# A change to a kernel

A Trainium2 kernel in Tile. Each change is traced through the code before it is run; then its result is given, and at the end why.

## The inputs

From the reference program:

~~~python
D_MODEL = 1024
BATCH = 1
SEQ = 256
DEPTH = 2
N_MIXERS = 2
N_HEADS = 16
HEAD_DIM = D_MODEL // N_HEADS
MOBA_BLOCK = 256
MOBA_TOPK = 3
Q_CHUNK = 32
ROPE_THETA = 10000.0
CONV_WIDTH = 3
D_FF = 2816
RMS_EPS = 1e-6
NEG_INF = -1e30
N_CONV_LAYERS = (DEPTH + 1) // 2
N_ATTN_LAYERS = DEPTH // 2
kernel_name = "hybrid_shortconv_moba_convffn"
_drawn_inputs = setup_inputs
def setup_inputs(seed: int = 0) -> dict:
    key = jax.random.key(seed)
    ks = jax.random.split(key, 16)
    D = D_MODEL
    f32 = jnp.float32
    def nrm(k, shape, scale):
        return jax.random.normal(k, shape, dtype=f32) * scale
    return {
        "x": nrm(ks[0], (BATCH, SEQ, D), 1.0),
        "mix_norm": 1.0 + nrm(ks[1], (DEPTH, D), 0.02),
        "sc_w_in": nrm(ks[2], (N_CONV_LAYERS, D, 3 * D), D ** -0.5),
        "sc_w_conv": nrm(ks[3], (N_CONV_LAYERS, CONV_WIDTH, D), CONV_WIDTH ** -0.5),
        "sc_w_out": nrm(ks[4], (N_CONV_LAYERS, D, D), D ** -0.5),
        "moba_w_qkv": nrm(ks[5], (N_ATTN_LAYERS, D, 3 * D), D ** -0.5),
        "moba_w_o": nrm(ks[6], (N_ATTN_LAYERS, D, D), D ** -0.5),
        "ffn_norm": 1.0 + nrm(ks[7], (DEPTH, D), 0.02),
        "ffn_w_up": nrm(ks[8], (DEPTH, D, 2 * D_FF), D ** -0.5),
        "ffn_w_conv": nrm(ks[9], (DEPTH, CONV_WIDTH, 2 * D_FF), CONV_WIDTH ** -0.5),
        "ffn_w_down": nrm(ks[10], (DEPTH, D_FF, D), D_FF ** -0.5),
        "final_norm": 1.0 + nrm(ks[11], (D,), 0.02),
    }
def setup_inputs(seed=0):
    import zlib
    import numpy as np
    out = dict(_drawn_inputs(seed))
    spreads = {}
    factors = {'ffn_norm': 3.469, 'final_norm': 2.827}
    for name, (base, spread) in spreads.items():
        noise = np.random.default_rng([zlib.crc32(name.encode()), seed]).standard_normal(out[name].shape)
        drawn = base * np.exp(spread * noise) if base else spread * noise
        out[name] = __import__('jax').numpy.asarray(drawn.astype(out[name].dtype))
    for name, factor in factors.items():
        out[name] = (out[name] * factor).astype(out[name].dtype)
    return out
~~~

## The kernel

This version passes the check below.

~~~python
from contextlib import ExitStack
import numpy as np
import concourse.bass as bass
import concourse.tile as tile
from concourse import mybir
from concourse._compat import with_exitstack
F32 = mybir.dt.float32
F32R = mybir.dt.float32r
AF = mybir.ActivationFunctionType
ALU = mybir.AluOpType
P = 128
D = 1024
T = 256
DFF = 2816
NH = 16
HD = 64
ND = D // P
NF = DFF // P
EPS = 1e-6
NEG = -1e30
U = 1024
U0 = 3 * 2 * P
LAG_MIX = 3
LAG_FFN = 4
NG = 5
LOADS = 4
SPLITS = 6
NBIG = 14
NT = 10
NPS = 7
WARM = 13
def weight_plan():
    plan = [("first", q) for q in range(4)]
    for j in range(ND):
        if j:
            plan += [("in", 0, 1, j), ("in", 0, 2, j), ("in", 0, 0, j)]
        if j >= LAG_MIX:
            plan.append(("out", 0, j - LAG_MIX))
    plan += [("out", 0, j) for j in range(ND - LAG_MIX, ND)]
    for layer in range(2):
        if layer == 1:
            plan += [("v", h, c) for h in range(2) for c in range(4)]
            for p in range(ND):
                plan += [("q", p), ("k", p)]
            plan += [("o", p) for p in range(ND)]
        for j in range(NF):
            plan += [("up", layer, 0, j), ("up", layer, 1, j)]
            if j >= LAG_FFN:
                plan.append(("down", layer, j - LAG_FFN))
        plan += [("down", layer, j) for j in range(NF - LAG_FFN, NF)]
    return plan
PLAN = weight_plan()
INDEX = {k: i for i, k in enumerate(PLAN)}
NU = len(PLAN)
WIDTH = [U0 if k[0] == "first" else U for k in PLAN]
CHUNKS = [[0], [1], [2], [3], [4]]
while CHUNKS[-1][-1] + 1 < NU:
    _s = CHUNKS[-1][-1] + 1
    CHUNKS.append(list(range(_s, min(_s + 2, NU))))
CHUNK_OF = {u: (c, sum(WIDTH[v] for v in us if v < u)) for c, us in enumerate(CHUNKS) for u in us}
CHUNK_WIDTH = [sum(WIDTH[u] for u in us) for us in CHUNKS]
CHUNK_START = [P * sum(CHUNK_WIDTH[:c]) for c in range(len(CHUNKS))]
class InOrder:
    def __init__(self, tc, engine):
        self.tc, self.engine, self.last = tc, engine, None
    def __getattr__(self, name):
        f = getattr(self.engine, name)
        def call(*args, **kw):
            r = f(*args, **kw)
            if self.last is not None:
                self.tc.add_manual_dep(
                    r.ins,
                    self.last.name,
                    mybir.DependencyInfo(
                        mybir.DependencyClass.NoSync, mybir.DependencyReason.DATA
                    ),
                    reason="issue order",
                )
            self.last = r.ins
            return r
        return call
@with_exitstack
def trunk(ctx: ExitStack, tc: tile.TileContext, x, wall, gains, small, ropes, masks, out):
    nc = tc.nc
    V, S, G, E = (InOrder(tc, e) for e in (nc.vector, nc.scalar, nc.gpsimd, nc.tensor))
    cp = ctx.enter_context(tc.tile_pool(name="cp", bufs=1))
    wp = ctx.enter_context(tc.tile_pool(name="wp", bufs=LOADS))
    ap_ = ctx.enter_context(tc.tile_pool(name="act", bufs=2))
    pp = ctx.enter_context(tc.tile_pool(name="pp", bufs=4, space=bass.MemoryType.PSUM))
    xt = [cp.tile([P, 2, T], F32, name=f"xt{i}") for i in range(4)]
    gn_c = cp.tile([P, NG * ND], F32, name="gn_c")
    sm = cp.tile([P, 3 * ND + 2 * 3 * 2 * NF], F32, name="sm")
    rope_c = cp.tile([P, 4, T], F32, name="rope_c")
    mk = cp.tile([P, P + T + 2], F32, name="mk")
    ones = cp.tile([P, P], F32, name="ones")
    def gain(i, m):
        return gn_c[:, i * ND + m : i * ND + m + 1]
    def mix_tap(t, j):
        o = t * ND + j
        return sm[:, o : o + 1]
    def ffn_tap(layer, t, half, j):
        o = 3 * ND + ((layer * 3 + t) * 2 + half) * NF + j
        return sm[:, o : o + 1]
    state = {"dma": 0, "split": 0}
    raw, hi, lo = {}, {}, {}
    def load_chunk():
        c = state["dma"]
        state["dma"] += 1
        w = CHUNK_WIDTH[c]
        raw[c] = wp.tile([P, w], F32, name=f"raw{c}", tag="raw", bufs=LOADS)
        s = CHUNK_START[c]
        nc.sync.dma_start(raw[c], wall[s : s + P * w].rearrange("(p f) -> p f", p=P))
    def split_next():
        u = state["split"]
        if u >= NU:
            return
        state["split"] += 1
        c, o = CHUNK_OF[u]
        while state["dma"] <= min(c + LOADS - 1, len(CHUNKS) - 1):
            load_chunk()
        w = WIDTH[u]
        src = raw[c][:, o : o + w]
        hi[u] = wp.tile([P, w], F32R, name=f"hi{u}", tag="hi", bufs=SPLITS)
        lo[u] = wp.tile([P, w], F32R, name=f"lo{u}", tag="lo", bufs=SPLITS)
        S.activation(hi[u], src, AF.Copy)
        V.tensor_sub(lo[u], src, hi[u].bitcast(F32))
    def unit(key):
        u = INDEX[key]
        while state["split"] <= u:
            split_next()
        return hi[u], lo[u]
    tasks = []
    def spawn(*gens):
        tasks.extend(gens)
    def slot(splits=1):
        for _ in range(splits):
            split_next()
        for g in sorted(tasks, key=lambda g: g.__name__ != "rotate"):
            if next(g, StopIteration) is StopIteration:
                tasks.remove(g)
    def bank(name, tag="b"):
        return pp.tile([P, 2, T], F32, name=name, tag=tag, bufs=4)
    class Norm:
        def __init__(self):
            self.xh, self.xl, self.acc = [None] * ND, [None] * ND, None
    def xslice(m):
        return xt[m // 2][:, m % 2, :]
    def square(i, pair, nm, engine=None):
        sq = ap_.tile([P, 2, T], F32, name=f"sq{i}_{pair}", tag="big", bufs=NBIG)
        if engine is None:
            S.activation(sq, xt[pair], AF.Square)
        else:
            engine.tensor_mul(sq, xt[pair], xt[pair])
        if pair == 0:
            nm.acc = sq
        else:
            acc = ap_.tile([P, 2, T], F32, name=f"acc{i}_{pair}", tag="big", bufs=NBIG)
            G.tensor_add(acc, nm.acc, sq)
            nm.acc = acc
    def scaled(i, pair, nm):
        for m in (2 * pair, 2 * pair + 1):
            xh = ap_.tile([P, T], F32R, name=f"xh{i}_{m}", tag=f"xh{m}", bufs=1)
            xl = ap_.tile([P, T], F32R, name=f"xl{i}_{m}", tag=f"xl{m}", bufs=1)
            S.activation(xh, xslice(m), AF.Copy, scale=gain(i, m))
            V.scalar_tensor_tensor(
                xl, xslice(m), gain(i, m), xh.bitcast(F32), op0=ALU.mult, op1=ALU.subtract
            )
            nm.xh[m], nm.xl[m] = xh, xl
    def prep(i, pair, nm):
        scaled(i, pair, nm)
        if pair:
            square(i, pair - 1, nm)
        if pair == 3:
            square(i, pair, nm)
            split_next()
            split_next()
    def table(func):
        t = ap_.tile([P, 1], F32, name="table", tag="table", bufs=1)
        S.activation(t, ones[:, 0:1], func)
    def finish_norm(i, nm, squared=False, cols=False, tag="b"):
        ps = bank(f"ss{i}", tag=tag)
        total = half_tile(f"total{i}")
        G.tensor_add(total, nm.acc[:, 0, :], nm.acc[:, 1, :])
        E.matmul(ps[:, 0, :], ones, total, start=True, stop=True)
        if cols:
            for t in range(2):
                E.matmul(
                    ps[:, 1, t : t + 1],
                    total[:, t * P : (t + 1) * P],
                    ones[:, 0:1],
                    start=False,
                    stop=True,
                    skip_group_check=True,
                )
        n = T + 2 if cols else T
        rms = ap_.tile([P, T + 2], F32, name=f"rms{i}", tag="rms", bufs=1)
        ss = ps.rearrange("p a t -> p (a t)")[:, :n]
        mean = ap_.tile([P, T + 2], F32, name=f"mean{i}", tag="mean", bufs=1)
        V.tensor_scalar(mean[:, :n], ss, 1.0 / D, EPS, op0=ALU.mult, op1=ALU.add)
        S.activation(rms[:, :n], mean[:, :n], AF.Sqrt)
        nm.r = ap_.tile([P, T + 2], F32, name=f"rstd{i}", tag="rstd", bufs=2)
        V.reciprocal(nm.r[:, :n], rms[:, :n])
        if squared:
            nm.r2 = ap_.tile([P, T], F32, name=f"rstd2{i}", tag="rstd2", bufs=1)
            V.tensor_mul(nm.r2, nm.r[:, :T], nm.r[:, :T])
    def passes(dst, w, a, start, stop):
        wh, wl = w
        ah, al = a
        kw = {"skip_group_check": True}
        E.matmul(dst, wh, ah, start=start, stop=False, **kw)
        E.matmul(dst, wh, al, start=False, stop=False, **kw)
        E.matmul(dst, wl, ah, start=False, stop=stop, **kw)
    def project(dst, w, nm, ks=range(ND), start=True):
        wh, wl = w
        for k in ks:
            s = slice(k * P, (k + 1) * P)
            passes(
                dst, (wh[:, s], wl[:, s]), (nm.xh[k], nm.xl[k]), start=start and k == 0, stop=k == ND - 1
            )
    class Accum:
        def __init__(self, name):
            self.b = [bank(f"{name}{i}", tag="a") for i in range(4)]
        def add(self, key, a, first, last, ms=range(ND)):
            wh, wl = unit(key)
            for m in ms:
                s = slice(m * P, (m + 1) * P)
                passes(
                    self.b[m // 2][:, m % 2, :],
                    (wh[:, s], wl[:, s]),
                    a,
                    start=first and m % 2 == 0,
                    stop=last,
                )
        def finish(self, keys, parts, then):
            for pair in range(4):
                for m in (2 * pair, 2 * pair + 1):
                    for n, (key, a) in enumerate(zip(keys, parts)):
                        self.add(key, a, False, n == len(keys) - 1, [m])
                V.tensor_add(xt[pair], xt[pair], self.b[pair])
                if pair:
                    then(pair - 1)
            then(3)
    def split_act(h, l, v):
        S.activation(h, v, AF.Copy)
        V.tensor_sub(l, v, h.bitcast(F32))
    def half_tile(name):
        return ap_.tile([P, T], F32, name=name, tag="t", bufs=NT)
    def pair_tile(name):
        return ap_.tile([P, 2, T], F32, name=name, tag="big", bufs=NBIG)
    def split_tiles(name):
        return tuple(
            ap_.tile([P, T], F32R, name=name + c, tag="ps" + c, bufs=NPS) for c in "hl"
        )
    def taps(y, src, w):
        S.activation(y, src, AF.Copy, scale=w(2))
        V.scalar_tensor_tensor(y[:, 1:], src[:, : T - 1], w(1), y[:, 1:], op0=ALU.mult, op1=ALU.add)
        V.scalar_tensor_tensor(y[:, 2:], src[:, : T - 2], w(0), y[:, 2:], op0=ALU.mult, op1=ALU.add)
    V.memset(ones, 1.0)
    nc.sync.dma_start(gn_c, gains)
    for i in range(4):
        nc.sync.dma_start(xt[i], x[:, 2 * i : 2 * i + 2, :])
        load_chunk()
    nc.sync.dma_start(sm, small)
    ident = mk[:, 0:P]
    causal1 = mk[:, P : P + T]
    causal0 = causal1[:, P:T]
    hmask = [mk[:, P + T + h : P + T + h + 1] for h in range(2)]
    table(AF.Sqrt)
    busy = bank("busy", tag="a")
    for _ in range(WARM):
        E.matmul(busy[:, 0, :P], ones, ones, start=True, stop=True)
    nm = Norm()
    ys = {}
    def mix_cv(j, cv_ps, out_y):
        cn, cv, y = (half_tile(f"{n}{j}") for n in ("cn", "cv", "y"))
        V.tensor_mul(cn, cv_ps[:, 0, :], nm0.r2)
        V.tensor_mul(cv, cv_ps[:, 1, :], cn)
        yield
        taps(y, cv, lambda t: mix_tap(t, j))
        G.tensor_mul(y, y, nm0.r[:, :T])
        out_y.append(y)
    def mix_b(j, b_ps, in_y):
        yield
        yb = half_tile(f"yb{j}")
        V.tensor_mul(yb, b_ps[:, 0, :], in_y[0])
        yield
        ys[j] = split_tiles(f"ys{j}")
        split_act(*ys[j], yb)
    nm0 = nm
    cv_ps, b_ps = bank("cv0"), bank("b0")
    dsts = (cv_ps[:, 0, :], cv_ps[:, 1, :], b_ps[:, 0, :])
    for q in range(4):
        scaled(0, q, nm)
        square(0, q, nm, G)
        wh, wl = unit(("first", q))
        for k2 in range(2):
            for i, dst in enumerate(dsts):
                s = slice((2 * i + k2) * P, (2 * i + k2 + 1) * P)
                k = 2 * q + k2
                passes(
                    dst, (wh[:, s], wl[:, s]), (nm.xh[k], nm.xl[k]), start=k == 0 and i != 1, stop=k == 7
                )
    for q in range(3):
        split_next()
    nc.sync.dma_start(rope_c, ropes)
    nc.sync.dma_start(mk, masks)
    box0, cv0_ps, b0_ps = [], cv_ps, b_ps
    for j in range(1, ND):
        cv_ps, b_ps, box = bank(f"cv{j}"), bank(f"b{j}"), []
        project(cv_ps[:, 0, :], unit(("in", 0, 1, j)), nm)
        if j == 1:
            finish_norm(0, nm, squared=True, tag="a")
            spawn(mix_cv(0, cv0_ps, box0), mix_b(0, b0_ps, box0))
            slot(0)
            split_next()
        else:
            slot(1 + (j == 2))
        project(cv_ps[:, 1, :], unit(("in", 0, 2, j)), nm, start=False)
        spawn(mix_cv(j, cv_ps, box))
        slot()
        project(b_ps[:, 0, :], unit(("in", 0, 0, j)), nm)
        spawn(mix_b(j, b_ps, box))
        slot()
        if j >= LAG_MIX:
            if j == LAG_MIX:
                acc = Accum("mo")
            acc.add(("out", 0, j - LAG_MIX), ys[j - LAG_MIX], j == LAG_MIX, False)
            slot()
    for j in range(ND - LAG_MIX, ND - 2):
        acc.add(("out", 0, j), ys[j], False, False)
        slot()
    while tasks:
        slot(0)
    nm = Norm()
    acc.finish(
        [("out", 0, j) for j in (ND - 2, ND - 1)],
        [ys[j] for j in (ND - 2, ND - 1)],
        lambda pair: prep(1, pair, nm),
    )
    def ffn(layer, nm, i, then):
        acc, ps = Accum(f"fo{layer}"), {}
        gus = {}
        def whole(j):
            gn, y = pair_tile(f"gn{layer}_{j}"), pair_tile(f"gy{layer}_{j}")
            s, p = half_tile(f"s{layer}_{j}"), half_tile(f"p{layer}_{j}")
            V.tensor_mul(gn, gus[j], nm.r[:, None, :T].to_broadcast([P, 2, T]))
            yield
            for h in range(2):
                taps(y[:, h, :], gn[:, h, :], lambda t: ffn_tap(layer, t, h, j))
            yield
            S.activation(s, y[:, 0, :], AF.Silu)
            V.tensor_mul(p, s, y[:, 1, :])
            yield
            ps[j] = split_tiles(f"ps{layer}_{j}")
            split_act(*ps[j], p)
        for j in range(NF):
            gu = gus[j] = bank(f"gu{layer}_{j}")
            wg, wu = unit(("up", layer, 0, j)), unit(("up", layer, 1, j))
            if j == 0:
                for ks in ((0, 1), (2, 3), (4, 5), (6, 7)):
                    project(gu[:, 0, :], wg, nm, ks)
                    project(gu[:, 1, :], wu, nm, ks, start=False)
                slot()
                slot()
            else:
                project(gu[:, 0, :], wg, nm)
                if j == 1:
                    finish_norm(i, nm)
                    table(AF.Silu)
                    spawn(whole(0))
                slot()
                project(gu[:, 1, :], wu, nm, start=False)
                spawn(whole(j))
                slot()
            if j >= LAG_FFN:
                acc.add(("down", layer, j - LAG_FFN), ps[j - LAG_FFN], j == LAG_FFN, False)
                slot()
        for j in range(NF - LAG_FFN, NF - 2):
            acc.add(("down", layer, j), ps[j], False, False)
            slot()
        while tasks:
            slot(0)
        table(AF.Sqrt)
        acc.finish(
            [("down", layer, j) for j in (NF - 2, NF - 1)],
            [ps[j] for j in (NF - 2, NF - 1)],
            then,
        )
    nm2 = Norm()
    ffn(0, nm, 1, lambda pair: prep(2, pair, nm2))
    nm = nm2
    vz = [cp.tile([P, NH, P], F32, name=f"vz{t}") for t in range(2)]
    rope = cp.tile([P, 4, T], F32, name="rope")
    for t in range(2):
        G.memset(vz[t], 0.0)
    def evac_v(half, vps):
        for t in range(2):
            src = vps[t].rearrange("p a t -> p (a t)").rearrange("p (h d) -> p h d", d=HD)
            for e in range(2):
                S.activation(
                    vz[t][:, half * 8 + e : half * 8 + 8 : 2, e * HD : (e + 1) * HD],
                    src[:, e::2, :],
                    AF.Copy,
                    scale=nm.r[:, T + t : T + t + 1],
                )
            yield
    def scale_rope():
        for i in range(4):
            G.tensor_mul(rope[:, i, :], rope_c[:, i, :], nm.r[:, :T])
            yield
    for half in range(2):
        vps = [bank(f"v{half}_{t}") for t in range(2)]
        for c in range(4):
            wh, wl = unit(("v", half, c))
            for k2 in range(2):
                k = 2 * c + k2
                s = slice(k2 * 512, (k2 + 1) * 512)
                for t in range(2):
                    ts_ = slice(t * P, (t + 1) * P)
                    dst = vps[t].rearrange("p a t -> p (a t)")
                    kw = {"skip_group_check": True}
                    E.matmul(dst, nm.xh[k][:, ts_], wh[:, s], start=k == 0, stop=False, **kw)
                    E.matmul(dst, nm.xl[k][:, ts_], wh[:, s], start=False, stop=False, **kw)
                    E.matmul(dst, nm.xh[k][:, ts_], wl[:, s], start=False, stop=k == 7, **kw)
            if half == 0 and c == 3:
                finish_norm(2, nm, cols=True)
                spawn(scale_rope())
            if c == 3:
                spawn(evac_v(half, vps))
            slot()
            if c == 3 and half == 0:
                table(AF.Exp)
    os_, qs, prs, pts = {}, {}, {}, {}
    def rotate(p, ps):
        rot, t1, qk, kz = (pair_tile(f"{n}{p}") for n in ("rot", "t1", "qk", "kz"))
        S.activation(rot[0:64], ps[64:128], AF.Copy)
        S.activation(rot[64:128], ps[0:64], AF.Copy)
        V.tensor_mul(t1, ps, rope[:, 0:2, :])
        G.tensor_mul(rot, rot, rope[:, 2:4, :])
        yield
        V.tensor_add(qk, t1, rot)
        for h in range(2):
            S.activation(kz[:, h, :], qk[:, 1, :], AF.Copy, scale=hmask[h])
        qs[p] = (qk[:, 0, :], kz)
    def scores(p):
        q, kz = qs.pop(p)
        s0 = bank(f"s0_{p}", tag="a" if p < ND - 3 else "b")
        s1 = bank(f"s1_{p}", tag="a" if p < ND - 3 else "b")
        E.matmul(s0[:, :, :P], q[:, 0:P], kz[:, :, :P], start=True, stop=True)
        E.matmul(s1, q[:, P:T], kz, start=True, stop=True)
        spawn(softmax(p, s0, s1))
    def softmax(p, s0, s1):
        sm0, sm1 = pair_tile(f"sm0_{p}"), pair_tile(f"sm1_{p}")
        mx, nmx, sums, inv = (
            ap_.tile([P, 4], F32, name=f"{n}{p}", tag=n) for n in ("mx", "nmx", "sums", "inv")
        )
        parts = [
            (2 * h + t, src[:, h, :n], dst[:, h, :n], msk)
            for h in range(2)
            for t, (src, dst, msk, n) in enumerate(((s0, sm0, causal0, P), (s1, sm1, causal1, T)))
        ]
        for c, src, dst, msk in parts:
            V.tensor_tensor_reduce(
                dst, src, msk, op0=ALU.add, op1=ALU.max, scale=1.0, scalar=-3.0e38,
                accum_out=mx[:, c : c + 1],
            )
        V.tensor_scalar(nmx, mx, -1.0, None, op0=ALU.mult)
        yield
        for c, _, dst, _ in parts:
            S.activation(dst, dst, AF.Exp, bias=nmx[:, c : c + 1], accum_out=sums[:, c : c + 1])
        yield
        V.reciprocal(inv, sums)
        for c, _, dst, _ in parts:
            V.tensor_scalar(dst, dst, inv[:, c : c + 1], None, op0=ALU.mult)
        prs[p] = (sm0, sm1)
    def transpose(p):
        sm0, sm1 = prs.pop(p)
        pts[p] = []
        for h in range(2):
            pt = bank(f"pt{p}_{h}", tag="a" if p < ND - 3 else "b").rearrange("p a t -> p (a t)")
            E.transpose(pt[:, 0:P], sm0[:, h, 0:P], ident)
            E.transpose(pt[:, P:T], sm1[:, h, 0:P], ident)
            E.transpose(pt[:, T : T + P], sm1[:, h, P:T], ident)
            sb = pair_tile(f"ptsb{p}_{h}").rearrange("p a t -> p (a t)")[:, : T + P]
            if h == 0:
                S.activation(sb, pt[:, : T + P], AF.Copy)
            else:
                V.tensor_copy(sb, pt[:, : T + P])
            pts[p].append(sb)
    def values(p):
        pt = pts.pop(p)
        o = bank(f"o{p}")
        kw = {"skip_group_check": True}
        for h in range(2):
            v0, v1 = vz[0][:, 2 * p + h, :], vz[1][:, 2 * p + h, :]
            E.matmul(o[:, 0, :], v0, pt[h][:, 0:T], start=h == 0, stop=False, **kw)
            E.matmul(o[:, 0, P:T], v1, pt[h][:, T : T + P], start=False, stop=h == 1, **kw)
        os_[p] = tuple(
            ap_.tile([P, T], F32R, name=f"o{c}{p}", tag=f"o{c}{p}", bufs=1) for c in "hl"
        )
        split_act(*os_[p], o[:, 0, :])
    def attention():
        if qs:
            scores(min(qs))
        if pts:
            values(min(pts))
        if prs:
            transpose(min(prs))
    for p in range(ND):
        qk_ps = bank(f"qk{p}")
        project(qk_ps[:, 0, :], unit(("q", p)), nm)
        slot()
        project(qk_ps[:, 1, :], unit(("k", p)), nm, start=False)
        spawn(rotate(p, qk_ps))
        slot()
        attention()
    acc = Accum("ao")
    def end(p):
        if p == 0:
            values(ND - 4)
        if p == 1:
            scores(ND - 1)
            transpose(ND - 3)
            next(tasks[-1])
        if p == 2:
            values(ND - 3)
            transpose(ND - 2)
        if p == 3:
            values(ND - 2)
            transpose(ND - 1)
        if p == 4:
            values(ND - 1)
            table(AF.Sqrt)
    for p in range(ND - 2):
        acc.add(("o", p), os_[p], p == 0, False)
        slot()
        end(p)
    nm = Norm()
    acc.finish(
        [("o", p) for p in (ND - 2, ND - 1)],
        [os_[p] for p in (ND - 2, ND - 1)],
        lambda pair: prep(3, pair, nm),
    )
    xg, squares = {}, {}
    ss_ps = None
    def add_squares(sq, first, final):
        for t in range(2):
            for h in range(2):
                E.matmul(
                    ss_ps[:, 0, t : t + 1],
                    sq[:, h, t * P : (t + 1) * P],
                    ones[:, 0:1],
                    start=first and t == 0 and h == 0,
                    stop=final and h == 1,
                    skip_group_check=True,
                )
    def then(pair):
        nonlocal ss_ps
        sq, xg[pair] = pair_tile(f"sq4_{pair}"), pair_tile(f"xg{pair}")
        squares[pair] = sq
        S.activation(sq, xt[pair], AF.Square)
        if pair in (1, 2):
            acc = squares[pair] = pair_tile(f"acc4_{pair}")
            G.tensor_add(acc, squares[pair - 1], sq)
        if pair == 3:
            ss_ps = bank("ss4")
            add_squares(squares[2], True, False)
            add_squares(squares[3], False, True)
        for h in range(2):
            S.activation(xg[pair][:, h, :], xt[pair][:, h, :], AF.Copy, scale=gain(4, 2 * pair + h))
    ffn(1, nm, 3, then)
    mean, rms, r = (ap_.tile([P, 2], F32, name=f"{n}4", tag=f"{n}4", bufs=1) for n in ("mean", "rms", "r"))
    V.tensor_scalar(mean, ss_ps[:, 0, 0:2], 1.0 / D, EPS, op0=ALU.mult, op1=ALU.add)
    S.activation(rms, mean, AF.Sqrt)
    V.reciprocal(r, rms)
    r_ps = bank("r4")
    for t in range(2):
        dg = half_tile(f"dg{t}")[:, :P]
        V.tensor_scalar(dg, ident, r[:, t : t + 1], None, op0=ALU.mult)
        E.matmul(r_ps[:, 0, t * P : (t + 1) * P], ones, dg, start=t == 0, stop=t == 1, skip_group_check=True)
    for pair in range(4):
        o = pair_tile(f"of{pair}")
        cuts = (0, 1, 2) if pair == 0 else (0, 2)
        for a, b in zip(cuts, cuts[1:]):
            V.tensor_mul(
                o[:, a:b, :], xg[pair][:, a:b, :], r_ps[:, 0:1, :].to_broadcast([P, b - a, T])
            )
            (nc.sync if pair % 2 else nc.scalar).dma_start(
                out[:, 2 * pair + a : 2 * pair + b, :], o[:, a:b, :]
            )
def shape_constants():
    half = HD // 2
    inv = np.float32(10000.0) ** (-np.arange(half, dtype=np.float32) / np.float32(half))
    ang = np.arange(T, dtype=np.float32)[:, None] * inv.astype(np.float32)[None, :]
    cos, sin = np.cos(ang).T, np.sin(ang).T
    c4 = np.concatenate([cos] * 4, 0)
    s4 = np.concatenate([-sin, -sin, sin, sin], 0)
    scale = np.float32(HD**-0.5)
    ropes = np.stack([c4 * scale, c4, s4 * scale, s4], 1).astype(np.float32)
    masks = np.zeros((P, P + T + 2), np.float32)
    masks[:, :P] = np.eye(P)
    row, col = np.arange(P)[:, None], np.arange(P)[None, :]
    masks[:, 2 * P : 3 * P] = np.where(col <= row, 0.0, NEG)
    for h in range(2):
        masks[:, P + T + h] = (np.arange(P) // 32) % 2 == h
    return ropes, masks
def kernel(**inputs):
    import concourse.bacc as bacc
    from concourse.bass_utils import run_bass_kernel_spmd
    a = {k: np.asarray(v) for k, v in inputs.items()}
    def columns(w, c):
        return w[:, c].reshape(ND, P, len(c)).transpose(1, 0, 2)
    def head_columns(base, p):
        h = base + 2 * p * HD + np.arange(2 * HD).reshape(2, 2, HD // 2)
        return h.transpose(1, 0, 2).reshape(-1)
    def weight(key):
        kind = key[0]
        if kind == "first":
            w = a["sc_w_in"][0].reshape(4, 2, P, 3, ND, P)[key[1], :, :, :, 0, :]
            return w[:, :, [1, 2, 0]].transpose(1, 2, 0, 3)
        if kind == "in":
            return columns(a["sc_w_in"][0], key[2] * D + key[3] * P + np.arange(P))
        if kind == "out":
            return a["sc_w_out"][0][key[2] * P : (key[2] + 1) * P]
        if kind == "up":
            return columns(a["ffn_w_up"][key[1]], key[2] * DFF + key[3] * P + np.arange(P))
        if kind == "down":
            return a["ffn_w_down"][key[1]][key[2] * P : (key[2] + 1) * P]
        if kind == "v":
            w = a["moba_w_qkv"][0][:, 2 * D + key[1] * 512 : 2 * D + (key[1] + 1) * 512]
            return w.reshape(ND, P, 512)[2 * key[2] : 2 * key[2] + 2].transpose(1, 0, 2)
        if kind in "qk":
            return columns(a["moba_w_qkv"][0], head_columns(D * "qk".index(kind), key[1]))
        return a["moba_w_o"][0][key[1] * P : (key[1] + 1) * P]
    units = [np.ascontiguousarray(weight(k)).reshape(P, -1) for k in PLAN]
    wall = np.concatenate(
        [np.concatenate([units[u] for u in us], 1).reshape(-1) for us in CHUNKS]
    )
    gains = np.stack(
        [a["mix_norm"][0], a["ffn_norm"][0], a["mix_norm"][1], a["ffn_norm"][1], a["final_norm"]]
    )
    small = np.concatenate(
        [a["sc_w_conv"][0].reshape(3 * ND, P), a["ffn_w_conv"].reshape(2 * 3 * 2 * NF, P)]
    ).T
    ropes, masks = shape_constants()
    arrays = {
        "x": a["x"][0].T.reshape(ND, P, T).transpose(1, 0, 2),
        "wall": wall,
        "gains": gains.reshape(NG * ND, P).T,
        "small": small,
        "ropes": ropes,
        "masks": masks,
    }
    arrays = {k: np.ascontiguousarray(v) for k, v in arrays.items()}
    nc = bacc.Bacc("TRN2", target_bir_lowering=False, num_devices=1)
    args = [
        nc.dram_tensor(n, v.shape, mybir.dt.from_np(v.dtype), kind="ExternalInput").ap()
        for n, v in arrays.items()
    ]
    args.append(nc.dram_tensor("out", (P, ND, T), F32, kind="ExternalOutput").ap())
    with tile.TileContext(nc) as tc:
        trunk(tc, *args)
    r = run_bass_kernel_spmd(nc, [arrays], core_ids=[0])
    got = np.asarray(r.results[0]["out"])
    return np.ascontiguousarray(got.transpose(2, 1, 0).reshape(1, T, D))
~~~

## The check

Each version is built for the chip and then run in the instruction-level simulator with its race detector on. The run must end, and the outputs must be finite and agree with the reference within bounds. A version can fail by a data race, a semaphore race, a deadlock, NaN or inf, wrong values, a read of memory that it has not written, or a refusal by the build. The simulator fills memory that was never written with NaN and refuses most reads of bytes that still belong to an earlier tile. Tile gives a tile its slot at its first write; tiles of one tag take their slots in the order in which the code first writes them, while other ready work may be reordered; a deadlock over slots is found when the kernel is built. The race detector takes semaphore waits and drains, with what follows from them, as order. Queue order serves between TensorE's matmuls and transposes, except in the row-tile case below; on another engine it does not order a compute instruction's write after an earlier compute instruction's read, whatever the distance. It also counts as data races, when nothing orders them, two engines on one PSUM bank and 32-partition quadrant, reads included; two matmuls from different row tiles of one tiling mode into one bank and quadrant; and two Pool instructions in which different Q7 cores both read or both write the same 16 partitions, the cores being counted from each operand's start partition. A wait on an engine's compute instruction covers its earlier compute instructions. Most reads of SBUF or PSUM bytes last written under another tensor's name are refused, padding included.

## Change 1, to the kernel above

~~~diff
--- before.py
+++ after.py
@@ -195,9 +195,7 @@
         n = T + 2 if cols else T
         rms = ap_.tile([P, T + 2], F32, name=f"rms{i}", tag="rms", bufs=1)
         ss = ps.rearrange("p a t -> p (a t)")[:, :n]
-        mean = ap_.tile([P, T + 2], F32, name=f"mean{i}", tag="mean", bufs=1)
-        V.tensor_scalar(mean[:, :n], ss, 1.0 / D, EPS, op0=ALU.mult, op1=ALU.add)
-        S.activation(rms[:, :n], mean[:, :n], AF.Sqrt)
+        S.activation(rms[:, :n], ss, AF.Sqrt, bias=eps, scale=1.0 / D)
         nm.r = ap_.tile([P, T + 2], F32, name=f"rstd{i}", tag="rstd", bufs=2)
         V.reciprocal(nm.r[:, :n], rms[:, :n])
         if squared:
@@ -256,6 +254,8 @@
         V.scalar_tensor_tensor(y[:, 1:], src[:, : T - 1], w(1), y[:, 1:], op0=ALU.mult, op1=ALU.add)
         V.scalar_tensor_tensor(y[:, 2:], src[:, : T - 2], w(0), y[:, 2:], op0=ALU.mult, op1=ALU.add)
     V.memset(ones, 1.0)
+    eps = cp.tile([P, 1], F32, name="eps")
+    V.memset(eps, EPS)
     nc.sync.dma_start(gn_c, gains)
     for i in range(4):
         nc.sync.dma_start(xt[i], x[:, 2 * i : 2 * i + 2, :])
@@ -559,9 +559,9 @@
         sq, xg[pair] = pair_tile(f"sq4_{pair}"), pair_tile(f"xg{pair}")
         squares[pair] = sq
         S.activation(sq, xt[pair], AF.Square)
-        if pair in (1, 2):
-            acc = squares[pair] = pair_tile(f"acc4_{pair}")
-            G.tensor_add(acc, squares[pair - 1], sq)
+        if pair in (1, 3):
+            acc = squares[pair - pair // 2] = pair_tile(f"acc4_{pair}")
+            (G if pair == 1 else V).tensor_add(acc, squares[pair // 2], squares[pair - pair // 2])
         if pair == 3:
             ss_ps = bank("ss4")
             add_squares(squares[2], True, False)
@@ -569,9 +569,8 @@
         for h in range(2):
             S.activation(xg[pair][:, h, :], xt[pair][:, h, :], AF.Copy, scale=gain(4, 2 * pair + h))
     ffn(1, nm, 3, then)
-    mean, rms, r = (ap_.tile([P, 2], F32, name=f"{n}4", tag=f"{n}4", bufs=1) for n in ("mean", "rms", "r"))
-    V.tensor_scalar(mean, ss_ps[:, 0, 0:2], 1.0 / D, EPS, op0=ALU.mult, op1=ALU.add)
-    S.activation(rms, mean, AF.Sqrt)
+    rms, r = (ap_.tile([P, 2], F32, name=f"{n}4", tag=f"{n}4", bufs=1) for n in ("rms", "r"))
+    S.activation(rms, ss_ps[:, 0, 0:2], AF.Sqrt, bias=eps, scale=1.0 / D)
     V.reciprocal(r, rms)
     r_ps = bank("r4")
     for t in range(2):
~~~

### Trace

**Step 1. The hunks.**
- Hunk 1, `finish_norm`: the `mean` tile (tag "mean", `ap_` pool) and its Vector `tensor_scalar` go. ScalarE now reads `ss` from PSUM directly, with `bias=eps, scale=1.0 / D`, into `rms`.
- Hunk 2, setup: `eps`, a [128, 1] F32 tile in `cp`, is filled by `V.memset(eps, EPS)` after the memset of `ones`.
- Hunk 3, the last `then`: the condition becomes `pair in (1, 3)`. The accumulator goes under `squares[pair - pair // 2]`, the add reads `squares[pair // 2]` and `squares[pair - pair // 2]`, and the engine is GpSimd for pair 1, Vector for pair 3. The tiles have tag "big", 14 slots.
- Hunk 4, the final norm: the [128, 2] `mean` goes, and ScalarE reads `ss_ps[:, 0, 0:2]` with the `eps` bias.

**Step 2. Who writes `eps` before its first read?** The name is bound in `trunk` at the line after `V.memset(ones, 1.0)`. `finish_norm` is a closure defined earlier, but it is first called in the `j == 1` trip of the mixer loop, after the binding. `V.memset(eps, EPS)` writes all 128 partitions of the one column. The pool `cp` has bufs=1, and no other tile there is named `eps`, so its slot is not recycled. Tile makes the ScalarE read wait on the Vector write. The name resolves and the bytes are written.

**Step 3. Are the new activation operands legal?** ScalarE may read PSUM, and the bias is a per-partition [128, 1] F32 operand in SBUF. The Trainium skill (ScalarE: Activation LUTs) gives the operation as func(scale * in + bias), with scale an immediate here. For `finish_norm(0)` and the others without `cols`, n = 256, and `ss` is the first 256 columns of the bank, all written by `E.matmul(ps[:, 0, :], ones, total, ...)`. With `cols`, n = 258, and columns 256 and 257 are written by the two matmuls into `ps[:, 1, t : t + 1]`. The value is sqrt(sum / 1024 + 1e-6), the same formula as before. The operands are allowed.

**Step 4. Does removing the Vector read of PSUM lose an order?** Formerly Vector read the bank and ScalarE read `mean`; now ScalarE is the only reader of `ps`. The release of `ps` depends on its accessors, so the next user of the slot waits on ScalarE instead. `V.reciprocal(nm.r[:, :n], rms[:, :n])` still depends on `rms`. The bank is private to this tile, so TensorE and ScalarE meet there only through the tracked dependency. No wait was hand-written here, so none is left behind.

**Step 5. Hunk 4.** `rms` and `r` keep their tags "rms4" and "r4". `ss_ps[:, 0, 0:2]` is written by `add_squares`, columns t = 0 and 1. The read is on partitions 0 to 127 with two columns. The expression matches the removed pair. Whether `ss_ps` holds the right sum depends on hunk 3.

**Step 6. Hunk 3, pair 0.** `squares[0] = sq` with sq = sq4_0, written by `S.activation(sq, xt[pair], AF.Square)`. The condition fails for 0, so nothing is added.

**Step 7. Hunk 3, pair 1.** First `squares[1] = sq4_1`, and ScalarE writes it. Then the line

`acc = squares[pair - pair // 2] = pair_tile(f"acc4_{pair}")`

has pair // 2 = 0, so its key is 1 - 0 = 1. Does the add still see sq4_1? Python evaluates the right side, then binds `acc`, then stores the same tile in `squares[1]`. The next line is a separate statement:

`(G if pair == 1 else V).tensor_add(acc, squares[pair // 2], squares[pair - pair // 2])`

Its arguments are now acc4_1, `squares[0]` = sq4_0 and `squares[1]` = acc4_1. The second input is the destination itself. No earlier instruction writes acc4_1: it came from `pair_tile` one line above. So the GpSimd add reads 512 fp32 per partition of a tile that has no writer.

The old line read `sq`, a local name that the rebinding did not touch. The new line looks it up again through the dictionary after the entry has been replaced. sq4_1 is never read by anything afterwards.

**Step 8. What are those bytes?** Tag "big" has 14 slots of 2 × 256 × 4 = 2048 bytes. By the time of the second FFN they have gone through many tiles: the `sq` and `acc` tiles of the norms, `rot`, `t1`, `qk`, `kz`, the softmax tiles, then `gn` and `gy` for 22 values of j. A slot handed to acc4_1 was therefore last written under another tile's name. Tile gives a slot at the first write, and here the first write is the very instruction that reads. The read meets either bytes of an earlier tile, which are refused, or, if the tile is rejected before it has an address, a read of a tile that nothing wrote. Both are the same fault.

**Step 9. Pair 2.** `squares[2] = sq4_2`; no add.

**Step 10. Pair 3.** `squares[3] = sq4_3`. With pair // 2 = 1 the key is 3 - 1 = 2, so `squares[2] = acc4_3` replaces sq4_2. The Vector add gets acc4_3, `squares[1]` = acc4_1 and `squares[2]` = acc4_3: the same self-read again. `add_squares(squares[2], True, False)` and `add_squares(squares[3], False, True)` would then sum acc4_3 and sq4_3. Had the operand been sq4_2, the total would have been all four squares, so the intent is a real computation and not a stub. As written, sq4_1 and sq4_2 fall out of the total, so the values would be wrong as well if the reads were let through.

**Step 11. Space and engine neighbours.** Tiles `mean` and `mean4` go and a 4-byte column padded to its slot comes, so SBUF does not grow. The GpSimd add has both operands in SBUF on partitions 0 to 127, so each core stays on its own 16. Nothing here comes before the fault.

**Step 12. Weighing.** Hunks 1, 2 and 4 close on `V.memset(eps, EPS)` and the tracked dependencies. Hunk 3 reads acc4_1 before any write, on every schedule, because the operand is the destination; acc4_3 repeats it. Wrong or NaN values would only follow from that read, so they rank below it. Forecast: the version fails with a read of memory that was never written or still belongs to an earlier tile, at the pair 1 `tensor_add`.

Verdict before the run: it reads memory that it has not written, or goes out of bounds (chance of passing: 2 in 100).

### Result

The version read memory that it had not written, or went out of bounds.

~~~text
RuntimeError: Attempt to read data for sbuf tensor acc4_1_7365 (id: 1054) accessed memory that's potentially conflicting with
  - gy1_16_6704 (line 247, id: 977)
~~~

## Trying a fix

Steps 7 and 8 found it. The message's reader, acc4_1_7365 (id 1054), is the pair 1 accumulator read as its own input; gy1_16_6704 (line 247, id 977) is the earlier layer 1, j = 16 tile on those bytes. Step 10's acc4_3 needs the same cure.

~~~diff
--- before.py
+++ after.py
@@ -561,6 +561,7 @@
         S.activation(sq, xt[pair], AF.Square)
         if pair in (1, 3):
-            acc = squares[pair - pair // 2] = pair_tile(f"acc4_{pair}")
+            acc = pair_tile(f"acc4_{pair}")
             (G if pair == 1 else V).tensor_add(acc, squares[pair // 2], squares[pair - pair // 2])
+            squares[pair - pair // 2] = acc
         if pair == 3:
             ss_ps = bank("ss4")
~~~

Storing after the add makes pair 1 read sq4_0 and sq4_1, and pair 3 read acc4_1 and sq4_2; the matmuls then sum acc4_3 and sq4_3, all four squares. Four sq4, four xg and two acc4 tiles make ten, and with four output tiles fill 14 slots exactly. The final ScalarE read of ss_ps may not have run before, but its dependencies are tracked, so a second fault is unlikely. Chance of passing: 94 in 100.

The patched version passed the check.

The pass confirms that both adds now read written tiles and that the final sum agrees with the reference; the patched version was not run on a chip. The patch cures the fault by storing each sum after its add, adds no order of its own and gives up no part of the change. Reading the local `sq` would have mended pair 1 but not pair 3, which needs the older `squares[2]`. The `eps` hunks passed only together with this one.

## Why change 1 failed

The deciding rule comes from the stated check: most reads of bytes last written under another tensor's name are refused, this add's among them, and no instruction writes `acc4_1` before the add that reads it. An add in place on a tile that an earlier instruction has written would not break this rule. Before the change, the local name `sq` kept the add's input apart from the new dictionary entry.

A chip would be harmed too (not run): by the code, an earlier tile's stale data would enter the sum, while sq4_1 and sq4_2 would be missing from the final norm.

The trace in hindsight. Step 7 decided it, by evaluating the key and the order of the two statements; step 8 correctly foresaw a refused read of an earlier tile in tag "big". One clause of step 10 is false: with sq4_2 as the pair 3 operand alone, the total would still lack sq4_1, because acc4_1 reads itself; the pair 1 operand had to be sq4_1 as well. The first run settles step 8's alternative: acc4_1 had an address, and the bytes belonged to an earlier tile. That run reported nothing on the second self-read, acc4_3 in step 10; the patched version mends it too. The `eps` bias changes stay in the patched version, whose pass agrees with steps 2 to 5.

To carry over. When an edit replaces a local operand by a dictionary lookup, evaluate the key after any store made just before, and check that the lookup does not return the instruction's own unwritten output tile.
